# A change to a kernel

A Trainium2 kernel in Tile for eight cores. Each change is traced through the code before it is run; then its result is given, and at the end why.

## The inputs

From the reference program:

~~~python
D_MODEL = 1024
BATCH = 1
SEQ = 256
DEPTH = 2
CTX_LEN = 256
GRID_W = 64
D_MIX = D_MODEL
RET_DIM = D_MIX // 2
DIFF_DIM = D_MIX - RET_DIM
RET_HEADS = 4
RET_HEAD_DIM = RET_DIM // RET_HEADS
DIFF_HEADS = 4
DIFF_V_HEAD = DIFF_DIM // DIFF_HEADS
DIFF_QK_HEAD = DIFF_V_HEAD // 2
D_PROJ = 4 * RET_DIM + 3 * DIFF_DIM
PROJ_SPLITS = [RET_DIM, 2 * RET_DIM, 3 * RET_DIM, 4 * RET_DIM, 4 * RET_DIM + DIFF_DIM, 4 * RET_DIM + 2 * DIFF_DIM]
CHUNK = 128
Q_BLOCK = 128
D_FF = 2816
N_EXPERTS = 8
TOP_K = 2
N_DENSE = (DEPTH + 1) // 2
N_MOE = DEPTH // 2
ROPE_BASE = 10000.0
EPS = 1e-6
kernel_name = "hymba_retnet_diffattn_moe_prefix_block"
~~~

The reference program's inputs, by name, type and shape, before any split over the cores:

~~~text
x: bfloat16 [1, 256, 1024]
c: bfloat16 [1, 1024]
ctx: bfloat16 [1, 256, 1024]
c_ctx: bfloat16 [1024]
ada_w: bfloat16 [2, 1024, 6144]
ada_b: bfloat16 [2, 6144]
norm1_g: bfloat16 [2, 1024]
norm2_g: bfloat16 [2, 1024]
w_in: bfloat16 [2, 1024, 3584]
ret_decay_fwd: bfloat16 [2, 4]
ret_decay_bwd: bfloat16 [2, 4]
ret_gn_g: bfloat16 [2, 512]
diff_qn_g: bfloat16 [2, 64]
diff_kn_g: bfloat16 [2, 64]
lam_q1: bfloat16 [2, 64]
lam_k1: bfloat16 [2, 64]
lam_q2: bfloat16 [2, 64]
lam_k2: bfloat16 [2, 64]
diff_subln_g: bfloat16 [2, 128]
w_out: bfloat16 [2, 1024, 1024]
ffn_w_gate: bfloat16 [1, 1024, 2816]
ffn_w_up: bfloat16 [1, 1024, 2816]
ffn_w_down: bfloat16 [1, 2816, 1024]
router_w: bfloat16 [1, 1024, 8]
router_b: bfloat16 [1, 8]
moe_w_gate: bfloat16 [1, 8, 1024, 2816]
moe_w_up: bfloat16 [1, 8, 1024, 2816]
moe_w_down: bfloat16 [1, 8, 2816, 1024]
~~~

## The kernel

This version passes the check below. Parts that the changes do not touch are left out, as marked.

~~~python
import math
import ml_dtypes
import numpy as np
import concourse.bass as bass
import concourse.tile as tile
from concourse import mybir
BF = mybir.dt.bfloat16
F16 = mybir.dt.float16
F32 = mybir.dt.float32
I32 = mybir.dt.int32
AF = mybir.ActivationFunctionType
OP = mybir.AluOpType
AX = mybir.AxisListType
GROUPS = [list(range(8))]
EPS = 1e-6
C0 = 128
FB = ((0, 128), (128, 128), (256, 96))
NFE = 22
def input_shard_spec():
    c8 = ("core_a", "core_b", "hbm")
    c4 = ("core_a", "core_b")
    return {
# ... lines 23 to 39 left out
    def rope(t):
        ang = np.concatenate([(t // 64)[:, None] * inv, (t % 64)[:, None] * inv], 1)
        ang = np.concatenate([ang] * 4, 1).T
        return np.cos(ang), np.sin(ang)
# ... lines 44 to 65 left out
def kernel(tc: tile.TileContext, ins: dict, outs: list) -> None:
    nc = tc.nc
    ve, sc, gp, te, sy = nc.vector, nc.scalar, nc.gpsimd, nc.tensor, nc.sync
# ... lines 69 to 73 left out
    pid = nc.partition_id([mybir.EngineType.SP, mybir.EngineType.DVE, mybir.EngineType.PE])
# ... lines 75 to 77 left out
    with ExitStack() as st:
        cst = st.enter_context(tc.sbuf_pool(name="cst", bufs=1))
# ... lines 80 to 82 left out
        big = st.enter_context(tc.sbuf_pool(name="big", bufs=1))
        class Region:
            def __init__(self, lo, hi):
                self.lo, self.hi, self.at = lo, hi, lo
            def tile(self, shape, dt, name):
                n = math.prod(shape[1:]) * mybir.dt.size(dt)
                n = -(-n // 32) * 32
                assert self.at + n <= self.hi, (name, self.at, n, self.hi)
                t = big.tile(list(shape), dt, name=name, offset=self.at)
                self.at += n
                return t
        RB = 45056
        r_wg, r_wu, r_wd = (lambda: Region(0, RB)), (lambda: Region(RB, 2 * RB)), (lambda: Region(2 * RB, 3 * RB))
        S_LO, S_MID, S_HI = 3 * RB, 3 * RB + 27648, 3 * RB + 27648 + 14336
        reg_g, reg_u, reg_d = r_wg(), r_wu(), r_wd()
        s_hi0 = Region(S_MID, S_HI)
        def psum(name, dt=F32):
            return ps.tile([128, 2048 // mybir.dt.size(dt)], dt, name=name, tag="ps")
        def bc(ap, shape):
            return ap.to_broadcast(shape)
        epsc = cst.tile([128, 1], F32, name="epsc")
        ve.memset(epsc[:], EPS)
        LNEXP, SILU = "natural_log_exp_and_others", "silu_and_others"
        loaded, users = [None], []
        NOSYNC = mybir.DependencyInfo(mybir.DependencyClass.NoSync, mybir.DependencyReason.DATA)
        def table(name):
            t = sc.preload_act_table_set(name)
            for u in users:
                tc.add_manual_dep(t.ins, u, NOSYNC, reason="table")
            users.clear()
            loaded[0] = t.ins.name
        def actv(*a, **k):
            i = sc.activation(*a, **k)
            tc.add_manual_dep(i.ins, loaded[0], NOSYNC, reason="table")
            users.append(i.ins.name)
            return i
        table(LNEXP)
        def rsqrt(out, in_, scale=1.0):
            actv(out, in_, AF.Ln, bias=epsc[: out.shape[0]], scale=scale)
            actv(out, out, AF.Exp, scale=-0.5)
        def silu_exp(out, x, t):
            ve.tensor_scalar(t, x, -80.0, None, OP.max)
            actv(t, t, AF.Exp, scale=-1.0)
            actv(t, t, AF.Ln, bias=1.0)
            actv(t, t, AF.Exp, scale=-1.0)
            ve.tensor_tensor(out, t, x, OP.mult)
        SYNC = mybir.DependencyInfo(mybir.DependencyClass.Sync, mybir.DependencyReason.DATA)
        loads = {}
        def after(anchor, *starts):
            loads.setdefault(anchor, []).extend(starts)
        def reached(anchor, inst):
            for s in loads.pop(anchor, []):
                tc.add_manual_dep(s().ins, inst.ins.name, SYNC, reason=anchor)
        identb = cst.tile([128, 128], BF, name="identb")
        sy.dma_start(out=identb[:], in_=d_bf[:, :])
        rowa = cst.tile([28, 128], BF, name="rowa")
        rowb = cst.tile([40, 128], BF, name="rowb")
        sy.dma_start(out=rowa[12:20, :], in_=ins["c"][0, :].rearrange("(k p) -> k p", p=128))
        sy.dma_start(out=rowa[20:28, :], in_=ins["c_ctx"][:].rearrange("(k p) -> k p", p=128))
        sy.dma_start(out=rowa[0:12, :], in_=ins["ada_b"][:, :].rearrange("l (i p) -> (l i) p", p=128))
        ada0 = reg_u.tile([128, 8, 768], BF, "ada0")
        xn = reg_u.tile([128, 8, 512], F32, "xn")
        u_mark = reg_u.at
        xrow = reg_u.tile([128, 4, 1024], BF, "xrow")
        for xc, n in ((0, "x"), (1, "ctx")):
            sy.dma_start(out=xrow[:, 2 * xc : 2 * xc + 2, :], in_=ins[n][0].rearrange("(b p) d -> p b d", p=128))
        adaw = [ada0, reg_g.tile([128, 8, 768], BF, "ada1")]
        def load_ada(l, k):
            return sy.dma_start(
                out=adaw[l][:, k : k + 2, :],
                in_=ins["ada_w"][l, 128 * k : 128 * k + 256, :].rearrange("(k p) f -> p k f", p=128),
            )
        for k in range(0, 8, 2):
            load_ada(0, k)
        pcc = cst.tile([128, 272], F32, name="pcc")
# ... lines 158 to 160 left out
        dec = cst.tile([128, 4], BF, name="dec")
        for i, n in ((0, "ret_decay_fwd"), (2, "ret_decay_bwd")):
            sy.dma_start(out=dec[:, i : i + 2], in_=ins[n][:, :].rearrange("l o -> (l o)").partition_broadcast(128))
        f32c = cst.tile([128, 896], F32, name="f32c")
        sy.dma_start(out=f32c[:], in_=d_f32[:, 0:896])
        f32n = s_hi0.tile([128, 512], F32, "f32n")
# ... lines 167 to 172 left out
        f16c = cst.tile([128, 512], F16, name="f16c")
        sy.dma_start(out=f16c[:], in_=d_f16[:, :])
        ident, blk64, tri, ones16 = (f16c[:, 128 * i : 128 * i + 128] for i in range(4))
        rtmp = Region(S_LO, S_MID)
        lamv = rtmp.tile([128, 4, 2, 64], BF, "lamv")
# ... lines 178 to 183 left out
        rbt = cst.tile([128, 8], BF, name="rbt")
        rwt = cst.tile([128, 8, 8], BF, name="rwt")
        win, wout = [], []
        for l in range(2):
            reg = (reg_g, reg_d)[l]
            win.append(reg.tile([128, 8, 7, 128], BF, f"win{l}"))
            wout.append(reg.tile([128, 8, 1024], BF, f"wout{l}"))
        def load_win(l, k):
            v = ins["w_in"][l].rearrange("(k p) (g h c) -> h k p g c", p=128, g=7, h=4)
            return sy.dma_start(out=win[l][:, k], in_=v[bass.ds(head, 1), k].rearrange("o p g c -> (o p) g c"))
        def load_wout(l, k):
            return sy.dma_start(
                out=wout[l][:, k : k + 2],
                in_=ins["w_out"][l, 128 * k : 128 * k + 256, :].rearrange("(k p) f -> p k f", p=128),
            )
        d_mark = reg_d.at
        wfg = reg_d.tile([128, 8, 352], BF, "wfg")
        wfu = reg_d.tile([128, 8, 352], BF, "wfu")
        wfd = s_hi0.tile([128, 3, 1024], BF, "wfd")
        def load_ffn(dst, n, k):
            return sy.dma_start(out=dst[:, k : k + 4], in_=ins[n][0, 128 * k : 128 * k + 512, :].rearrange("(k p) f -> p k f", p=128))
        def load_wfd(i):
            f0, fn = FB[i]
            return sy.dma_start(out=wfd[:fn, i, :], in_=ins["ffn_w_down"][0, f0 : f0 + fn, :])
        def load_router():
            sy.dma_start(out=rbt[:], in_=ins["router_b"][0, :].partition_broadcast(128))
            return sy.dma_start(out=rwt[:], in_=ins["router_w"][0].rearrange("(k p) e -> p k e", p=128))
        ru, rg_, rd = r_wu(), r_wg(), r_wd()
        NP = NFE // 2
        wu, wg, wd = [None] * NP, [None] * NP, [None] * NP
        def load_gu(dst, reg, n, f):
            dst[f] = reg.tile([128, 8, 256], BF, f"{n}{f}")
            return sy.dma_start(out=dst[f][:], in_=ins[n][0, 0, :, 256 * f : 256 * f + 256].rearrange("(k p) f -> p k f", p=128))
        def load_wd(f):
            wd[f] = rd.tile([128, 2, 1024], BF, f"wd{f}")
            return sy.dma_start(out=wd[f][:], in_=ins["moe_w_down"][0, 0, 256 * f : 256 * f + 256, :].rearrange("(f p) d -> p f d", p=128))
# ... lines 220 to 234 left out
        cola = cst.tile([128, 28], F32, name="cola")
        ve.tensor_copy(cola[:], tpa[:, 0:28])
        th = cst.tile([128, 16], F32, name="th")
        sil = cst.tile([128, 16], F32, name="sil")
        silu_exp(sil[:], cola[:, 12:28], th[:])
        silc = cst.tile([128, 8, 2], F16, name="silc")
        ve.tensor_copy(silc[:].rearrange("p k v -> p v k"), sil[:].rearrange("p (v k) -> p v k", v=2))
        modt = [None, None]
        def gather(src, shape, dt, name, reg=None):
            sh = [shape[0], 8] + list(shape[1:])
            dst = reg.tile(sh, dt, name) if reg else act.tile(sh, dt, name=name)
            with tc.collective(replica_groups=GROUPS, shared_outs=[dst[:]], sems=1) as cc:
                cc.remote_dma_broadcast_einops(dst[:], src[:], remote_sem=cc.sems[0], repeat="R p f -> S p R f")
                cc.wait_inc(cc.sems[0], 16, acquire=[dst[:]])
            return dst
        def gather_h(src, nx, name, reg):
            dst = reg.tile([128, 8 * nx, 8, 32], F16, name)
            sv = src.rearrange("p (a j) -> p a j", j=32)
            m = 4 * nx
            with tc.collective(replica_groups=GROUPS, shared_outs=[dst[:]], sems=2) as cc:
                for i in range(2):
                    cc.remote_dma_broadcast_einops(
                        dst[:, m * i : m * i + m], sv[:, m * i : m * i + m], remote_sem=cc.sems[i], repeat="R p a j -> S p a R j"
                    )
                for i in range(2):
                    cc.wait_inc(cc.sems[i], 16, acquire=[dst[:, m * i : m * i + m]])
            return dst[:].rearrange("p (k x) S j -> p k (x S j)", k=8)
        def alltoall(src, F, name, reg=None):
            dst = reg.tile([128, 8, F], F16, name) if reg else act.tile([128, 8, F], F16, name=name)
            with tc.collective(replica_groups=GROUPS, shared_outs=[dst[:]], sems=1) as cc:
                cc.remote_dma_broadcast_einops(dst[:], src[:], remote_sem=cc.sems[0], rearrange="R p S f -> S p R f")
                cc.wait_inc(cc.sems[0], 16, acquire=[dst[:]])
            return dst
        def ada(l):
            mp = psum(f"mp{l}")
            for k in range(8):
                for i in range(6):
                    te.matmul(mp[:, 2 * i : 2 * i + 2], adaw[l][:, k, 128 * i : 128 * i + 128], silc[:, k, :], start=(k == i == 0), stop=(k == 7 and i == 5))
            mine = cst.tile([128, 12], F32, name=f"modmine{l}")
            ve.tensor_tensor(
                mine[:].rearrange("p (i v) -> p i v", v=2),
                mp[:, 0:12].rearrange("p (i v) -> p i v", v=2),
                bc(cola[:, 6 * l : 6 * l + 6].unsqueeze(2), [128, 6, 2]),
                OP.add,
            )
            full = gather(mine, [128, 12], F32, f"mod{l}")
            modt[l] = full[:].rearrange("p r (i v) -> p (r i) v", v=2)
        def mod(l, j):
            return modt[l][:, 8 * j : 8 * j + 8, :]
        ab = {}
        def make_ab(l):
            for n, (g, js, jc) in enumerate(((g1[l], 0, 1), (g2[l], 3, 4))):
                a = cst.tile([128, 8, 2], F32, name=f"A{l}{n}")
                i = ve.scalar_tensor_tensor(a[:], mod(l, jc), 1.0, bc(g.unsqueeze(2), [128, 8, 2]), OP.add, OP.mult)
                if n == 0:
                    reached(f"mod{l}", i)
                ab[l, n] = (a, mod(l, js))
        xsq = rtmp.tile([128, 4], F32, "xsq")
        for b in range(4):
            junk = rtmp.tile([128, 1024], BF, f"junkx{b % 2}") if b < 2 else junks[b % 2]
            junks = [junk] if b == 0 else (junks + [junk] if b == 1 else junks)
            if b % 2 == 0:
                actv(junk[:], xrow[:, b], AF.Square, accum_out=xsq[:, b : b + 1])
            else:
                ve.scalar_tensor_tensor(junk[:], xrow[:, b], 1.0, xrow[:, b], OP.mult, OP.mult, accum_out=xsq[:, b : b + 1])
        xps = [psum(f"xps{i}", BF) for i in range(4)]
        for k in range(8):
            for b in range(4):
                te.transpose(
                    xps[k // 2][:, 512 * (k % 2) + 128 * b : 512 * (k % 2) + 128 * b + 128],
                    xrow[:, b, 128 * k : 128 * k + 128],
                    identb[:],
                )
        onesb = cst.tile([128, 128], BF, name="onesb")
        ve.memset(onesb[:], 1.0 / 1024)
        one1 = cst.tile([128, 128], BF, name="one1")
        gp.memset(one1[:], 1.0)
        xr_ = rtmp.tile([128, 4], F32, "xr_")
        rsqrt(xr_[:], xsq[:], 1.0 / 1024)
        xrh = rtmp.tile([128, 4], BF, "xrh")
        ve.tensor_copy(xrh[:], xr_[:])
        xrl = rtmp.tile([128, 2, 4], F32, "xrl")
        ve.tensor_copy(xrl[:, 0], xrh[:])
        ve.tensor_tensor(xrl[:, 1], xr_[:], xrl[:, 0], OP.subtract)
        rxp = psum("rxp")
        dg = rtmp.tile([128, 8, 128], BF, "dg")
        for b in range(4):
            for c in range(2):
                ve.tensor_scalar(dg[:, 2 * b + c], identb[:], xrl[:, c, b : b + 1], None, OP.mult)
            for c in range(2):
                te.matmul(rxp[:, 128 * b : 128 * b + 128], one1[:], dg[:, 2 * b + c], start=(c == 0), stop=(c == 1))
        ada(0)
        rstx = rtmp.tile([128, 512], F32, "rstx")
        sc.copy(rstx[:], rxp[:])
        xres = act.tile([128, 8, 2, 32], F32, name="xres")
        for q in range(4):
            v = xps[q][:].rearrange("p (k f) -> p k f", k=2)
            ve.tensor_tensor(xn[:, 2 * q : 2 * q + 2], v, bc(rstx[:].unsqueeze(1), [128, 2, 512]), OP.mult)
        for q in range(4):
            ve.tensor_copy(
                xres[:, 2 * q : 2 * q + 2].rearrange("p k x (s i) -> p (k x s) i", s=2),
                xps[q][:].rearrange("p (a f) -> p a f", f=128)[:, :, bass.ds(pid * 16, 16)],
            )
        tpb = psum("tpb", BF)
        te.transpose(tpb[:, 0:40], rowb[:], identb[:40, :40])
        cols = cst.tile([128, 40], F32, name="cols")
        ve.tensor_copy(cols[:], tpb[:, 0:40])
        g1 = [cols[:, 8 * l : 8 * l + 8] for l in range(2)]
        g2 = [cols[:, 16 + 8 * l : 24 + 8 * l] for l in range(2)]
        make_ab(0)
        reg_u.at = u_mark
        h0 = reg_u.tile([128, 8, 512], F16, "h0")
        h0lo = reg_u.tile([128, 8, 512], F16, "h0lo")
        A, B = ab[0, 0]
        h32 = [rtmp.tile([128, 512], F32, f"h32{i}") for i in range(3)]
        for k in range(8):
            t = h32[k % 3]
            for x in range(2):
                xs = slice(256 * x, 256 * x + 256)
                actv(h0[:, k, xs], xn[:, k, xs], AF.Identity, scale=A[:, k, x : x + 1], bias=B[:, k, x : x + 1])
            for x in range(2):
                xs = slice(256 * x, 256 * x + 256)
                ve.tensor_scalar(t[:, xs], xn[:, k, xs], A[:, k, x : x + 1], B[:, k, x : x + 1], OP.mult, OP.add)
            (gp if k % 2 else ve).tensor_tensor(h0lo[:, k], t[:], h0[:, k], OP.subtract)
        lnt = cst.tile([128, 4], F32, name="lnt")
        lg = cst.tile([128, 4], F32, name="lg")
        absd = cst.tile([128, 4], F32, name="absd")
        actv(absd[:], dec[:], AF.Abs)
        actv(lnt[:], absd[:], AF.Exp, scale=-1.0)
        actv(lnt[:], lnt[:], AF.Ln, bias=1.0)
        mn = cst.tile([128, 4], F32, name="mn")
        ve.tensor_scalar(mn[:], dec[:], 0.0, None, OP.min)
        ve.tensor_tensor(lg[:], mn[:], lnt[:], OP.subtract)
        lnks = -0.5 * math.log(128.0)
        lgb = cst.tile([128, 4], F32, name="lgb")
        ve.tensor_scalar(lgb[:], lg[:], 256.0, lnks, OP.mult, OP.add)
        nlg = cst.tile([128, 4], F32, name="nlg")
        ve.tensor_scalar(nlg[:], lg[:], -1.0, None, OP.mult)
        kscol = cst.tile([128, 1], F32, name="kscol")
        ve.memset(kscol[:], lnks)
        dtab = [cst.tile([128, 4, 128], F32, name=f"D{l}") for l in range(2)]
        def make_dtab(l, reg):
            D = dtab[l]
            dl = reg.tile([128, 2, 128], F32, f"dl{l}")
            ad = reg.tile([128, 2, 128], F32, f"ad{l}")
            for b in range(2):
                gp.tensor_scalar(dl[:, b], jrow[:, 0:128], tk[l][:, b : b + 1], None, OP.subtract)
            actv(ad[:], dl[:], AF.Abs)
            ef = reg.tile([128, 2, 128], F32, f"ef{l}")
            eb = reg.tile([128, 2, 128], F32, f"eb{l}")
            actv(ef[:], ad[:], AF.Exp, scale=lg[:, l : l + 1], bias=kscol[:])
            actv(eb[:], ad[:], AF.Exp, scale=lg[:, 2 + l : 3 + l], bias=kscol[:])
            ve.scalar_tensor_tensor(ef[:], dl[:], 0.0, ef[:], OP.is_ge, OP.mult)
            ve.scalar_tensor_tensor(eb[:], dl[:], 0.0, eb[:], OP.is_le, OP.mult)
            gp.tensor_tensor(D[:, 0:2], ef[:], eb[:], OP.add)
            cf = reg.tile([128, 2, 128], F32, f"cf{l}")
            cb = reg.tile([128, 2, 128], F32, f"cb{l}")
            actv(cf[:], dl[:], AF.Exp, scale=lg[:, l : l + 1], bias=lgb[:, l : l + 1])
            actv(cb[:], dl[:], AF.Exp, scale=nlg[:, 2 + l : 3 + l], bias=lgb[:, 2 + l : 3 + l])
            gp.tensor_tensor(D[:, 2:4], cf[:], cb[:], OP.add)
        lp = rtmp.tile([128, 4, 64], F32, "lp")
        gp.tensor_tensor(lp[:, 0:2], lamv[:, 0], lamv[:, 1], OP.mult)
        gp.tensor_tensor(lp[:, 2:4], lamv[:, 2], lamv[:, 3], OP.mult)
        ls = cst.tile([128, 4], F32, name="ls")
        ve.tensor_reduce(ls[:], lp[:], AX.X, OP.add)
        actv(ls[:], ls[:], AF.Exp)
        nlam, lam_i = [], []
        for l in range(2):
            li = 0.8 - 0.6 * float(np.exp(-0.3 * l))
            t = cst.tile([128, 1], F32, name=f"nlam{l}")
            ve.scalar_tensor_tensor(t[:], ls[:, 2 + l : 3 + l], -li, ls[:, l : l + 1], OP.add, OP.subtract)
            nlam.append(t)
            lam_i.append(li)
        sclc = cst.tile([128, 8], F32, name="sclc")
        gp.tensor_copy(sclc[:, 0:2], cols[:, 32:34])
        for l in range(2):
            gp.tensor_scalar(sclc[:, 2 + l : 3 + l], cols[:, 34 + l : 35 + l], 1.0 - lam_i[l], None, OP.mult)
        gp.tensor_scalar(sclc[:, 4:6], cols[:, 36:38], 0.125, None, OP.mult)
        gp.tensor_copy(sclc[:, 6:8], cols[:, 38:40])
        ropes = []
        for l in range(2):
            gq, gk = sclc[:, 4 + l : 5 + l], sclc[:, 6 + l : 7 + l]
            rtq = cst.tile([128, 128], F32, name=f"rtq{l}")
            rtk = cst.tile([128, 128], F32, name=f"rtk{l}")
            cqg = cst.tile([128, 128], F32, name=f"cqg{l}")
            ckg = cst.tile([128, 256], F32, name=f"ckg{l}")
            gp.tensor_scalar(rtq[:], rt, gq, None, OP.mult)
            gp.tensor_scalar(rtk[:], rt, gk, None, OP.mult)
            gp.tensor_scalar(cqg[:], cosq, gq, None, OP.mult)
            gp.tensor_scalar(ckg[:], rope_k[l][0], gk, None, OP.mult)
            ropes.append((gq, gk, rtq, rtk, cqg, ckg))
        make_dtab(0, rtmp)
        def mixer(l, hk, hlok, hkb, hq, hloq):
            nx = 2 if l == 0 else 1
            nq = 128 * nx
            W = win[l]
            reg = Region(S_LO, S_MID)
            sink = rope_k[l][1]
            def mw(shape, dt, name):
                return reg.tile(shape, dt, name + str(l))
            gq, gk, rtq, rtk, cqg, ckg = ropes[l]
            dkp, dqp, rkp, rqp = psum("dkp"), psum("dqp"), psum("rkp"), psum("rqp")
            first = None
            for k in range(8):
                i = te.matmul(dkp[:], W[:, k, 5], hk(k), start=(k == 0), stop=False)
                first = first or i
                te.matmul(dqp[:, :nq], W[:, k, 4], hq(k), start=(k == 0), stop=False)
            reached(f"h{l}", first)
            for k in range(8):
                te.matmul(dkp[:], W[:, k, 5], hlok(k), start=False, stop=(k == 7))
                te.matmul(dqp[:, :nq], W[:, k, 4], hloq(k), start=False, stop=(k == 7))
            for k in range(8):
                te.matmul(rkp[:], W[:, k, 1], hk(k), start=(k == 0), stop=(k == 7))
                te.matmul(rqp[:, :nq], W[:, k, 0], hq(k), start=(k == 0), stop=(k == 7))
            sqk = mw([128, 512], F16, "sqk")
            sqq = mw([128, 256], F16, "sqq")
            kraw = mw([128, 256], F32, "kraw")
            qraw = mw([128, 128], F32, "qraw")
            actv(sqk[:], dkp[:], AF.Square)
            ve.tensor_copy(kraw[:], dkp[:, 0:256])
            actv(sqq[:, :nq], dqp[:, :nq], AF.Square)
            ve.tensor_copy(qraw[:], dqp[:, 0:128])
            msk, msq, rot = psum("msk"), psum("msq"), psum("rot")
            te.matmul(rot[:, 0:256], rtk[:], kraw[:], start=True, stop=True)
            te.matmul(msk[:], blk64, sqk[:], start=True, stop=True)
            te.matmul(rot[:, 256:384], rtq[:], qraw[:], start=True, stop=True)
            te.matmul(msq[:, :nq], blk64, sqq[:, :nq], start=True, stop=True)
            rsk = mw([128, 512], F32, "rsk")
            rsq = mw([128, 256], F32, "rsq")
            rsqrt(rsk[:], msk[:])
            rsqrt(rsq[:, :nq], msq[:, :nq])
            kf = mw([128, 512], F32, "kf")
            qf = mw([128, 256], F32, "qf")
            t1k = mw([128, 256], F32, "t1k")
            t1q = mw([128, 128], F32, "t1q")
            gp.tensor_tensor(t1k[:], kraw[:], ckg[:], OP.mult)
            gp.tensor_tensor(t1q[:], qraw[:], cqg[:], OP.mult)
            ve.tensor_tensor(kf[:, 0:256], rot[:, 0:256], sink, OP.mult)
            ve.tensor_tensor(qf[:, 0:128], rot[:, 256:384], sinq, OP.mult)
            ve.tensor_tensor(kf[:, 0:256], kf[:, 0:256], t1k[:], OP.add)
            ve.tensor_tensor(qf[:, 0:128], qf[:, 0:128], t1q[:], OP.add)
            ve.scalar_tensor_tensor(kf[:, 256:512], dkp[:, 256:512], gk, rsk[:, 256:512], OP.mult, OP.mult)
            ve.tensor_tensor(kf[:, 0:256], kf[:, 0:256], rsk[:, 0:256], OP.mult)
            ve.tensor_tensor(qf[:, 0:128], qf[:, 0:128], rsq[:, 0:128], OP.mult)
            if nx == 2:
                ve.scalar_tensor_tensor(qf[:, 128:256], dqp[:, 128:256], gq, rsq[:, 128:256], OP.mult, OP.mult)
            khi = mw([128, 512], F16, "khi")
            klo = mw([128, 512], F16, "klo")
            qhi = mw([128, 256], F16, "qhi")
            qlo = mw([128, 256], F16, "qlo")
            sc.copy(khi[:], kf[:])
            sc.copy(qhi[:, :nq], qf[:, :nq])
            ve.tensor_tensor(klo[:], kf[:], khi[:], OP.subtract)
            ve.tensor_tensor(qlo[:, :nq], qf[:, :nq], qhi[:, :nq], OP.subtract)
            v16 = mw([128, 4, 256], F16, "v16")
            for b in range(4):
                vp = psum("vp")
                for k in range(8):
                    te.matmul(vp[:, 0:256], hkb(k, b), W[:, k, 2:7:4, :], start=(k == 0), stop=(k == 7))
                sc.copy(v16[:, b], vp[:, 0:256])
            rk16 = mw([128, 512], F16, "rk16")
            rq16 = mw([128, 256], F16, "rq16")
            ve.tensor_copy(rk16[:], rkp[:])
            ve.tensor_copy(rq16[:, :nq], rqp[:, :nq])
            gps = psum("gps")
            for k in range(8):
                te.matmul(gps[:, :nq], W[:, k, 3], hq(k), start=(k == 0), stop=(k == 7))
            gth = mw([128, 256], F32, "gth")
            sg = mw([128, 256], F32, "sg")
            silu_exp(sg[:, :nq], gps[:, :nq], gth[:, :nq])
            send = act.tile([128, 8, 32 * nx], F16, name=f"mixs{l}")
            sv = send[:].rearrange("p S (t x i) -> p S t x i", t=2, i=16)
            regs = [reg, Region(S_LO, S_LO + 7168)]
            def diff(x):
                k0 = 0 if x == 0 else 2
                nb = 4 - k0
                nk = 128 * nb
                q0 = 128 * x
                def mw(shape, dt, name):
                    return regs[x].tile(shape, dt, name + str(l))
                p16 = mw([128, 2, 512], F16, f"p16{x}")
                sums = mw([128, 2], F32, f"sums{x}")
                nmx = mw([128, 2], F32, f"nmx{x}")
                for c in range(2):
                    pp = slice(64 * c, 64 * c + 64)
                    sp = psum("sp")
                    kk = slice(128 * k0, 512)
                    te.matmul(sp[:, :nk], qhi[pp, q0 : q0 + 128], khi[pp, kk], start=True, stop=False)
                    te.matmul(sp[:, :nk], qlo[pp, q0 : q0 + 128], khi[pp, kk], start=False, stop=False)
                    te.matmul(sp[:, :nk], qhi[pp, q0 : q0 + 128], klo[pp, kk], start=False, stop=True)
                    ve.reduce_max(nmx[:, c : c + 1], sp[:, :nk], AX.X, negate=True)
                    actv(p16[:, c, :nk], sp[:, :nk], AF.Exp, bias=nmx[:, c : c + 1], accum_out=sums[:, c : c + 1])
                rc = mw([128, 2], F32, f"rc{x}")
                ve.reciprocal(rc[:], sums[:])
                cf_ = mw([128, 1], F32, f"cf_{x}")
                ve.tensor_scalar(cf_[:], sums[:, 0:1], rc[:, 1:2], nlam[l][:], OP.mult, OP.mult)
                a16 = mw([128, 512], F16, f"a16{x}")
                ve.scalar_tensor_tensor(a16[:, :nk], p16[:, 1, :nk], cf_[:], p16[:, 0, :nk], OP.mult, OP.add)
                at = psum("at", F16)
                for b in range(nb):
                    te.transpose(at[:, 128 * b : 128 * b + 128], a16[:, 128 * b : 128 * b + 128], ident)
                atb = mw([128, 512], F16, f"atb{x}")
                ve.tensor_copy(atb[:, :nk], at[:, :nk])
                do = psum("do")
                for b in range(nb):
                    te.matmul(do[:, 0:128], atb[:, 128 * b : 128 * b + 128], v16[:, k0 + b, 128:256], start=(b == 0), stop=(b == nb - 1))
                junk = mw([128, 128], F16, f"junk{x}")
                ssq = mw([128, 1], F32, f"ssq{x}")
                actv(junk[:], do[:, 0:128], AF.Square, scale=rc[:, 0:1], accum_out=ssq[:])
                r2 = mw([128, 1], F32, f"r2{x}")
                rsqrt(r2[:], ssq[:], 1.0 / 128)
                yd = mw([128, 128], F16, f"yd{x}")
                ve.tensor_scalar(yd[:], do[:, 0:128], r2[:], rc[:, 0:1], OP.mult, OP.mult)
                yt2 = psum("yt2", F16)
                te.transpose(yt2[:, 0:128], yd[:], ident)
                actv(sv[:, :, 1, x, :], yt2[:, 0:128].rearrange("p (S i) -> p S i", i=16), AF.Identity, scale=sclc[:, 2 + l : 3 + l])
            def ret(x):
                k0 = 0 if x == 0 else 2
                nb = 4 - k0
                nk = 128 * nb
                q0 = 128 * x
                def mw(shape, dt, name):
                    return regs[x].tile(shape, dt, name + str(l))
                rs = psum("rs")
                for b in range(nb):
                    te.matmul(rs[:, 128 * b : 128 * b + 128], rk16[:, 128 * (k0 + b) : 128 * (k0 + b) + 128], rq16[:, q0 : q0 + 128], start=True, stop=True)
                sd = mw([128, 4, 128], F16, f"sd{x}")
                ve.tensor_tensor(sd[:, :nb], rs[:, :nk].rearrange("p (b q) -> p b q", q=128), dtab[l][:, 0:nb], OP.mult)
                ro = psum("ro")
                for b in range(nb):
                    te.matmul(ro[:, 0:128], sd[:, b], v16[:, k0 + b, 0:128], start=(b == 0), stop=(b == nb - 1))
                st6 = mw([128, 6], F32, f"st6{x}")
                mv = mw([128, 2], F32, f"mv{x}")
                ve.bn_stats(st6[:], ro[:, 0:128])
                ve.bn_aggr(mv[:], st6[:])
                rstd = mw([128, 1], F32, f"rstd{x}")
                rsqrt(rstd[:], mv[:, 1:2])
                y16 = mw([128, 128], F16, f"y16{x}")
                ve.tensor_scalar(y16[:], ro[:, 0:128], mv[:, 0:1], rstd[:], OP.subtract, OP.mult)
                yt = psum("yt", F16)
                te.transpose(yt[:, 0:128], y16[:], ident)
                ve.scalar_tensor_tensor(
                    sv[:, :, 0, x, :],
                    yt[:, 0:128].rearrange("p (S i) -> p S i", i=16),
                    sclc[:, l : l + 1],
                    sg[:, q0 : q0 + 128].rearrange("p (S i) -> p S i", i=16),
                    OP.mult,
                    OP.mult,
                )
            for x in range(nx):
                diff(x)
            for x in range(nx):
                ret(x)
            recv = alltoall(send, 32 * nx, f"mixr{l}")
            op = psum("op")
            nt = 32 * nx
            for d in range(8):
                for c in range(8):
                    t, h = divmod(c, 4)
                    i = te.matmul(
                        op[:, nt * d : nt * d + nt],
                        wout[l][:, c, 128 * d : 128 * d + 128],
                        recv[:, 2 * h : 2 * h + 2, 16 * nx * t : 16 * nx * (t + 1)],
                        start=(c == 0),
                        stop=(c == 7),
                    )
                    if d == c == 0:
                        reached(f"mix{l}", i)
            o5 = op[:, 0 : 8 * nt].rearrange("p (d s x i) -> p d s x i", d=8, s=2, x=nx)
            for x in range(nx):
                tmp = wk.tile([128, 8, 2, 16], F32, name="tmpo")
# ... lines 606 to 609 left out
        def norm_own(l, n, nx, name, lo=False):
            A, B = ab[l, n]
            T = 32 * nx
            sq = wk.tile([128, 8, 64], BF, name="sqo")
# ... lines 614 to 618 left out
            h = wk.tile([128, 8, 2, 32], F32, name="hown")
            hv = h[:, :, 0:nx, :]
            ve.tensor_tensor(hv, xr, bc(A[:, :, 0:nx].unsqueeze(3), [128, 8, nx, 32]), OP.mult)
            r = wk.tile([128, 64], F32, name="rown")
# ... lines 623 to 625 left out
            o = wk.tile([128, 512], F16, name="own16")[:, : 8 * T]
# ... lines 627 to 633 left out
            o2 = wk.tile([128, 512], F16, name="own16lo")[:, : 8 * T]
            ve.tensor_tensor(o2.rearrange("p (k x i) -> p k x i", k=8, x=nx), hv, ov, OP.subtract)
            return o, o2
        def xq(src):
            return lambda k: src[:, k].rearrange("p (x t) -> p x t", x=2)[:, :, bass.ds(half * 128, 128)]
# ... lines 639 to 643 left out
        a16 = reg.tile([128, 3, 512], F16, "affn")
        slf0 = None
        for f, (f0, fn) in enumerate(FB):
# ... lines 647 to 652 left out
            sl = reg.tile([128, 512], F16, f"slf{f}") if f < 2 else slf0
# ... lines 654 to 656 left out
        ys = reg.tile([128, 8, 512], F16, "ysend")
# ... lines 658 to 675 left out
        tmp = wk.tile([128, 16, 32], F32, name="tmpf")
# ... lines 677 to 681 left out
        reg_d.at = d_mark
        h1a = gather_h(h1, 2, "h1all", reg_d)
        h1l = gather_h(h1lo, 2, "h1loall", s_hi1)
        def sq_(src):
            v = src.rearrange("p k (a b) -> p k a b", b=32)
            return lambda k: v[:, k, 0:8, bass.ds(half * 16, 16)]
# ... lines 688 to 692 left out
        lt = act.tile([128, 2, 8], F32, name="lt")
# ... lines 694 to 698 left out
        mx8 = act.tile([128, 2, 8], F32, name="mx8")
# ... lines 700 to 702 left out
        le8 = act.tile([128, 2, 8], F32, name="le8")
        le = act.tile([128, 2], F32, name="le")
        ve.tensor_tensor(le8[:], lt[:], bc(onehot.unsqueeze(1), [128, 2, 8]), OP.mult)
        ve.tensor_reduce(le[:], le8[:], AX.X, OP.add)
        sel = act.tile([128, 2], F32, name="sel")
        ve.tensor_tensor(sel[:], le[:], v2, OP.is_ge)
        sel16 = act.tile([128, 2], F16, name="sel16")
        ve.tensor_copy(sel16[:], sel[:])
        ed = act.tile([128, 4], F32, name="ed")
# ... lines 712 to 714 left out
        den = act.tile([128, 2], F32, name="den")
        ve.tensor_scalar(den[:], ed[:, 2:4], 1.0, None, OP.add)
        ve.reciprocal(den[:], den[:])
        gate = act.tile([128, 2], F32, name="gate")
# ... lines 719 to 726 left out
        pos = act.tile([128, 3], F32, name="pos")
        ve.tensor_copy(pos[:], pop[:, 0:3])
        cnt = act.tile([128, 1], I32, name="cnt")
        ve.tensor_copy(cnt[:], pos[:, 2:3])
        table(SILU)
        htok = reg.tile([128, 2, 1024], F16, "htok")
# ... lines 733 to 740 left out
        zs = reg.tile([128, 8, 256], F16, "zsend")
        def expert_tiles(n, tag):
            return [
                reg.tile(shape, dt, nm + tag)
# ... lines 745 to 754 left out
            ]
        def expert(s0, n, first, tiles):
            P, Pg, pgt, hs, ae, y16, sla, slb = tiles
            for b in range(2):
# ... lines 759 to 783 left out
            for d in range(8):
# ... lines 785 to 792 left out
                else:
                    sc.copy(dst, src)
        tiles = expert_tiles(C0, "m")
        expert(0, C0, True, tiles)
        engines = [mybir.EngineType.PE, mybir.EngineType.Activation, mybir.EngineType.DVE, mybir.EngineType.Pool, mybir.EngineType.SP]
        nrows = nc.values_load(cnt[0:1, 0:1], engines=engines, min_val=0, max_val=256)
        with tc.If(nrows > C0):
            expert(C0, C0, False, tiles)
        zr = alltoall(zs, 256, "zrecv", Region(S_MID, S_HI))
        sp = psum("zsum")
        for r in range(8):
            te.matmul(sp[:, 0:256], ident, zr[:, r], start=(r == 0), stop=(r == 7))
        reg = r_wg()
        x4 = reg.tile([128, 8, 32], F32, "x4")
        ve.tensor_tensor(x4[:], sp[:, 0:256].rearrange("p (k i) -> p k i", i=32), bc(mod(1, 5)[:, :, 0:1], [128, 8, 32]), OP.mult)
        ve.tensor_tensor(x4[:], x4[:], xres[:, :, 0, :], OP.add)
        identf = cst.tile([128, 128], F32, name="identf")
        ve.tensor_copy(identf[:], ident)
        orow = reg.tile([32, 1024], BF, "orow")
        for c in range(2):
            tp = psum("tpo")
            for k in range(4):
                te.transpose(tp[:32, 128 * k : 128 * k + 128], x4[:, 4 * c + k, :], identf[:])
            (ve.tensor_copy if c else sc.copy)(orow[:, 512 * c : 512 * c + 512], tp[:32, :])
        oall = gather(orow, [32, 1024], BF, "oall", reg)
        ov = outs[0][0].rearrange("(s S i) d -> s i S d", s=2, S=8)
        for s in range(2):
            sy.dma_start(out=ov[s], in_=oall[16 * s : 16 * s + 16])
~~~

## The check

Each version is built for the chip and then run in the instruction-level simulator with its race detector on. The run must end, and the outputs must be finite and agree with the reference within bounds. A version can fail by a data race, a semaphore race, a deadlock, NaN or inf, wrong values, a read of memory that it has not written, or a refusal by the build. The simulator fills memory that was never written with NaN and refuses most reads of bytes that still belong to an earlier tile. Tile gives a tile its slot at its first write; tiles of one tag take their slots in the order in which the code first writes them, while other ready work may be reordered; a deadlock over slots is found when the kernel is built.

## Change 1, to the kernel above

~~~diff
--- before.py
+++ after.py
@@ -121,8 +121,8 @@
             actv(out, in_, AF.Ln, bias=epsc[: out.shape[0]], scale=scale)
             actv(out, out, AF.Exp, scale=-0.5)
         def silu_exp(out, x, t):
-            ve.tensor_scalar(t, x, -80.0, None, OP.max)
-            actv(t, t, AF.Exp, scale=-1.0)
+            actv(t, x, AF.Exp, scale=-1.0)
+            gp.tensor_scalar(t, t, 1e30, None, OP.min)
             actv(t, t, AF.Ln, bias=1.0)
             actv(t, t, AF.Exp, scale=-1.0)
             ve.tensor_tensor(out, t, x, OP.mult)
@@ -135,6 +135,10 @@
                 tc.add_manual_dep(s().ins, inst.ins.name, SYNC, reason=anchor)
         identb = cst.tile([128, 128], BF, name="identb")
         sy.dma_start(out=identb[:], in_=d_bf[:, :])
+        sel12 = cst.tile([128, 24], BF, name="sel12")
+        for l in range(2):
+            for v in range(2):
+                gp.tensor_copy(sel12[:, 12 * l + v : 12 * l + 12 : 2], identb[:, 6 * l : 6 * l + 6])
         rowa = cst.tile([28, 128], BF, name="rowa")
         rowb = cst.tile([40, 128], BF, name="rowb")
         sy.dma_start(out=rowa[12:20, :], in_=ins["c"][0, :].rearrange("(k p) -> k p", p=128))
@@ -269,14 +273,10 @@
             mp = psum(f"mp{l}")
             for k in range(8):
                 for i in range(6):
-                    te.matmul(mp[:, 2 * i : 2 * i + 2], adaw[l][:, k, 128 * i : 128 * i + 128], silc[:, k, :], start=(k == i == 0), stop=(k == 7 and i == 5))
+                    te.matmul(mp[:, 2 * i : 2 * i + 2], adaw[l][:, k, 128 * i : 128 * i + 128], silc[:, k, :], start=(k == i == 0), stop=False)
             mine = cst.tile([128, 12], F32, name=f"modmine{l}")
-            ve.tensor_tensor(
-                mine[:].rearrange("p (i v) -> p i v", v=2),
-                mp[:, 0:12].rearrange("p (i v) -> p i v", v=2),
-                bc(cola[:, 6 * l : 6 * l + 6].unsqueeze(2), [128, 6, 2]),
-                OP.add,
-            )
+            te.matmul(mp[:, 0:12], rowa[:12, :], sel12[:12, 12 * l : 12 * l + 12], start=False, stop=True)
+            sc.copy(mine[:], mp[:, 0:12])
             full = gather(mine, [128, 12], F32, f"mod{l}")
             modt[l] = full[:].rearrange("p r (i v) -> p (r i) v", v=2)
         def mod(l, j):
@@ -288,6 +288,7 @@
                 i = ve.scalar_tensor_tensor(a[:], mod(l, jc), 1.0, bc(g.unsqueeze(2), [128, 8, 2]), OP.add, OP.mult)
                 if n == 0:
                     reached(f"mod{l}", i)
+                    ab[l, "inst"] = i
                 ab[l, n] = (a, mod(l, js))
         xsq = rtmp.tile([128, 4], F32, "xsq")
         for b in range(4):
@@ -307,22 +308,17 @@
                 )
         onesb = cst.tile([128, 128], BF, name="onesb")
         ve.memset(onesb[:], 1.0 / 1024)
-        one1 = cst.tile([128, 128], BF, name="one1")
-        gp.memset(one1[:], 1.0)
         xr_ = rtmp.tile([128, 4], F32, "xr_")
         rsqrt(xr_[:], xsq[:], 1.0 / 1024)
-        xrh = rtmp.tile([128, 4], BF, "xrh")
-        ve.tensor_copy(xrh[:], xr_[:])
-        xrl = rtmp.tile([128, 2, 4], F32, "xrl")
-        ve.tensor_copy(xrl[:, 0], xrh[:])
-        ve.tensor_tensor(xrl[:, 1], xr_[:], xrl[:, 0], OP.subtract)
+        identf = cst.tile([128, 128], F32, name="identf")
+        gp.tensor_copy(identf[:], identb[:])
+        one1 = rtmp.tile([128, 128], F32, "one1")
+        gp.memset(one1[:], 1.0)
         rxp = psum("rxp")
-        dg = rtmp.tile([128, 8, 128], BF, "dg")
+        dg = rtmp.tile([128, 4, 128], F32, "dg")
         for b in range(4):
-            for c in range(2):
-                ve.tensor_scalar(dg[:, 2 * b + c], identb[:], xrl[:, c, b : b + 1], None, OP.mult)
-            for c in range(2):
-                te.matmul(rxp[:, 128 * b : 128 * b + 128], one1[:], dg[:, 2 * b + c], start=(c == 0), stop=(c == 1))
+            ve.tensor_scalar(dg[:, b], identf[:], xr_[:, b : b + 1], None, OP.mult)
+            te.matmul(rxp[:, 128 * b : 128 * b + 128], one1[:], dg[:, b], start=True, stop=True)
         ada(0)
         rstx = rtmp.tile([128, 512], F32, "rstx")
         sc.copy(rstx[:], rxp[:])
@@ -330,11 +326,6 @@
         for q in range(4):
             v = xps[q][:].rearrange("p (k f) -> p k f", k=2)
             ve.tensor_tensor(xn[:, 2 * q : 2 * q + 2], v, bc(rstx[:].unsqueeze(1), [128, 2, 512]), OP.mult)
-        for q in range(4):
-            ve.tensor_copy(
-                xres[:, 2 * q : 2 * q + 2].rearrange("p k x (s i) -> p (k x s) i", s=2),
-                xps[q][:].rearrange("p (a f) -> p a f", f=128)[:, :, bass.ds(pid * 16, 16)],
-            )
         tpb = psum("tpb", BF)
         te.transpose(tpb[:, 0:40], rowb[:], identb[:40, :40])
         cols = cst.tile([128, 40], F32, name="cols")
@@ -342,6 +333,9 @@
         g1 = [cols[:, 8 * l : 8 * l + 8] for l in range(2)]
         g2 = [cols[:, 16 + 8 * l : 24 + 8 * l] for l in range(2)]
         make_ab(0)
+        behind = ab[0, "inst"].ins.name
+        def late(inst):
+            tc.add_manual_dep(inst.ins, behind, NOSYNC, reason="late")
         reg_u.at = u_mark
         h0 = reg_u.tile([128, 8, 512], F16, "h0")
         h0lo = reg_u.tile([128, 8, 512], F16, "h0lo")
@@ -356,14 +350,19 @@
                 xs = slice(256 * x, 256 * x + 256)
                 ve.tensor_scalar(t[:, xs], xn[:, k, xs], A[:, k, x : x + 1], B[:, k, x : x + 1], OP.mult, OP.add)
             (gp if k % 2 else ve).tensor_tensor(h0lo[:, k], t[:], h0[:, k], OP.subtract)
+        for q in range(4):
+            late(ve.tensor_copy(
+                xres[:, 2 * q : 2 * q + 2].rearrange("p k x (s i) -> p (k x s) i", s=2),
+                xps[q][:].rearrange("p (a f) -> p a f", f=128)[:, :, bass.ds(pid * 16, 16)],
+            ))
         lnt = cst.tile([128, 4], F32, name="lnt")
         lg = cst.tile([128, 4], F32, name="lg")
         absd = cst.tile([128, 4], F32, name="absd")
-        actv(absd[:], dec[:], AF.Abs)
+        late(actv(absd[:], dec[:], AF.Abs))
         actv(lnt[:], absd[:], AF.Exp, scale=-1.0)
         actv(lnt[:], lnt[:], AF.Ln, bias=1.0)
         mn = cst.tile([128, 4], F32, name="mn")
-        ve.tensor_scalar(mn[:], dec[:], 0.0, None, OP.min)
+        late(ve.tensor_scalar(mn[:], dec[:], 0.0, None, OP.min))
         ve.tensor_tensor(lg[:], mn[:], lnt[:], OP.subtract)
         lnks = -0.5 * math.log(128.0)
         lgb = cst.tile([128, 4], F32, name="lgb")
@@ -379,7 +378,7 @@
             ad = reg.tile([128, 2, 128], F32, f"ad{l}")
             for b in range(2):
                 gp.tensor_scalar(dl[:, b], jrow[:, 0:128], tk[l][:, b : b + 1], None, OP.subtract)
-            actv(ad[:], dl[:], AF.Abs)
+            late(actv(ad[:], dl[:], AF.Abs))
             ef = reg.tile([128, 2, 128], F32, f"ef{l}")
             eb = reg.tile([128, 2, 128], F32, f"eb{l}")
             actv(ef[:], ad[:], AF.Exp, scale=lg[:, l : l + 1], bias=kscol[:])
@@ -396,7 +395,7 @@
         gp.tensor_tensor(lp[:, 0:2], lamv[:, 0], lamv[:, 1], OP.mult)
         gp.tensor_tensor(lp[:, 2:4], lamv[:, 2], lamv[:, 3], OP.mult)
         ls = cst.tile([128, 4], F32, name="ls")
-        ve.tensor_reduce(ls[:], lp[:], AX.X, OP.add)
+        late(ve.tensor_reduce(ls[:], lp[:], AX.X, OP.add))
         actv(ls[:], ls[:], AF.Exp)
         nlam, lam_i = [], []
         for l in range(2):
@@ -434,18 +433,27 @@
                 return reg.tile(shape, dt, name + str(l))
             gq, gk, rtq, rtk, cqg, ckg = ropes[l]
             dkp, dqp, rkp, rqp = psum("dkp"), psum("dqp"), psum("rkp"), psum("rqp")
-            first = None
             for k in range(8):
-                i = te.matmul(dkp[:], W[:, k, 5], hk(k), start=(k == 0), stop=False)
-                first = first or i
+                te.matmul(dkp[:], W[:, k, 5], hk(k), start=(k == 0), stop=False)
                 te.matmul(dqp[:, :nq], W[:, k, 4], hq(k), start=(k == 0), stop=False)
-            reached(f"h{l}", first)
-            for k in range(8):
-                te.matmul(dkp[:], W[:, k, 5], hlok(k), start=False, stop=(k == 7))
-                te.matmul(dqp[:, :nq], W[:, k, 4], hloq(k), start=False, stop=(k == 7))
             for k in range(8):
                 te.matmul(rkp[:], W[:, k, 1], hk(k), start=(k == 0), stop=(k == 7))
                 te.matmul(rqp[:, :nq], W[:, k, 0], hq(k), start=(k == 0), stop=(k == 7))
+            rk16 = mw([128, 512], F16, "rk16")
+            rq16 = mw([128, 256], F16, "rq16")
+            sc.copy(rk16[:], rkp[:])
+            sc.copy(rq16[:, :nq], rqp[:, :nq])
+            gps = psum("gps")
+            for k in range(8):
+                te.matmul(gps[:, :nq], W[:, k, 3], hq(k), start=(k == 0), stop=(k == 7))
+            gth = mw([128, 256], F32, "gth")
+            sg = mw([128, 256], F32, "sg")
+            silu_exp(sg[:, :nq], gps[:, :nq], gth[:, :nq])
+            for k in range(8):
+                i = te.matmul(dkp[:], W[:, k, 5], hlok(k), start=False, stop=(k == 7))
+                if k == 0:
+                    reached(f"h{l}", i)
+                te.matmul(dqp[:, :nq], W[:, k, 4], hloq(k), start=False, stop=(k == 7))
             sqk = mw([128, 512], F16, "sqk")
             sqq = mw([128, 256], F16, "sqq")
             kraw = mw([128, 256], F32, "kraw")
@@ -492,16 +500,6 @@
                 for k in range(8):
                     te.matmul(vp[:, 0:256], hkb(k, b), W[:, k, 2:7:4, :], start=(k == 0), stop=(k == 7))
                 sc.copy(v16[:, b], vp[:, 0:256])
-            rk16 = mw([128, 512], F16, "rk16")
-            rq16 = mw([128, 256], F16, "rq16")
-            ve.tensor_copy(rk16[:], rkp[:])
-            ve.tensor_copy(rq16[:, :nq], rqp[:, :nq])
-            gps = psum("gps")
-            for k in range(8):
-                te.matmul(gps[:, :nq], W[:, k, 3], hq(k), start=(k == 0), stop=(k == 7))
-            gth = mw([128, 256], F32, "gth")
-            sg = mw([128, 256], F32, "sg")
-            silu_exp(sg[:, :nq], gps[:, :nq], gth[:, :nq])
             send = act.tile([128, 8, 32 * nx], F16, name=f"mixs{l}")
             sv = send[:].rearrange("p S (t x i) -> p S t x i", t=2, i=16)
             regs = [reg, Region(S_LO, S_LO + 7168)]
@@ -524,20 +522,24 @@
                     te.matmul(sp[:, :nk], qhi[pp, q0 : q0 + 128], klo[pp, kk], start=False, stop=True)
                     ve.reduce_max(nmx[:, c : c + 1], sp[:, :nk], AX.X, negate=True)
                     actv(p16[:, c, :nk], sp[:, :nk], AF.Exp, bias=nmx[:, c : c + 1], accum_out=sums[:, c : c + 1])
+                yield
                 rc = mw([128, 2], F32, f"rc{x}")
                 ve.reciprocal(rc[:], sums[:])
                 cf_ = mw([128, 1], F32, f"cf_{x}")
                 ve.tensor_scalar(cf_[:], sums[:, 0:1], rc[:, 1:2], nlam[l][:], OP.mult, OP.mult)
                 a16 = mw([128, 512], F16, f"a16{x}")
                 ve.scalar_tensor_tensor(a16[:, :nk], p16[:, 1, :nk], cf_[:], p16[:, 0, :nk], OP.mult, OP.add)
+                yield
                 at = psum("at", F16)
                 for b in range(nb):
                     te.transpose(at[:, 128 * b : 128 * b + 128], a16[:, 128 * b : 128 * b + 128], ident)
                 atb = mw([128, 512], F16, f"atb{x}")
                 ve.tensor_copy(atb[:, :nk], at[:, :nk])
+                yield
                 do = psum("do")
                 for b in range(nb):
                     te.matmul(do[:, 0:128], atb[:, 128 * b : 128 * b + 128], v16[:, k0 + b, 128:256], start=(b == 0), stop=(b == nb - 1))
+                yield
                 junk = mw([128, 128], F16, f"junk{x}")
                 ssq = mw([128, 1], F32, f"ssq{x}")
                 actv(junk[:], do[:, 0:128], AF.Square, scale=rc[:, 0:1], accum_out=ssq[:])
@@ -545,6 +547,7 @@
                 rsqrt(r2[:], ssq[:], 1.0 / 128)
                 yd = mw([128, 128], F16, f"yd{x}")
                 ve.tensor_scalar(yd[:], do[:, 0:128], r2[:], rc[:, 0:1], OP.mult, OP.mult)
+                yield
                 yt2 = psum("yt2", F16)
                 te.transpose(yt2[:, 0:128], yd[:], ident)
                 actv(sv[:, :, 1, x, :], yt2[:, 0:128].rearrange("p (S i) -> p S i", i=16), AF.Identity, scale=sclc[:, 2 + l : 3 + l])
@@ -558,11 +561,14 @@
                 rs = psum("rs")
                 for b in range(nb):
                     te.matmul(rs[:, 128 * b : 128 * b + 128], rk16[:, 128 * (k0 + b) : 128 * (k0 + b) + 128], rq16[:, q0 : q0 + 128], start=True, stop=True)
+                yield
                 sd = mw([128, 4, 128], F16, f"sd{x}")
                 ve.tensor_tensor(sd[:, :nb], rs[:, :nk].rearrange("p (b q) -> p b q", q=128), dtab[l][:, 0:nb], OP.mult)
+                yield
                 ro = psum("ro")
                 for b in range(nb):
                     te.matmul(ro[:, 0:128], sd[:, b], v16[:, k0 + b, 0:128], start=(b == 0), stop=(b == nb - 1))
+                yield
                 st6 = mw([128, 6], F32, f"st6{x}")
                 mv = mw([128, 2], F32, f"mv{x}")
                 ve.bn_stats(st6[:], ro[:, 0:128])
@@ -571,6 +577,7 @@
                 rsqrt(rstd[:], mv[:, 1:2])
                 y16 = mw([128, 128], F16, f"y16{x}")
                 ve.tensor_scalar(y16[:], ro[:, 0:128], mv[:, 0:1], rstd[:], OP.subtract, OP.mult)
+                yield
                 yt = psum("yt", F16)
                 te.transpose(yt[:, 0:128], y16[:], ident)
                 ve.scalar_tensor_tensor(
@@ -581,10 +588,9 @@
                     OP.mult,
                     OP.mult,
                 )
-            for x in range(nx):
-                diff(x)
-            for x in range(nx):
-                ret(x)
+            live = [f(x) for x in range(nx) for f in (diff, ret)]
+            while live:
+                live = [g for g in live if next(g, 0) is None]
             recv = alltoall(send, 32 * nx, f"mixr{l}")
             op = psum("op")
             nt = 32 * nx
@@ -806,8 +812,6 @@
         x4 = reg.tile([128, 8, 32], F32, "x4")
         ve.tensor_tensor(x4[:], sp[:, 0:256].rearrange("p (k i) -> p k i", i=32), bc(mod(1, 5)[:, :, 0:1], [128, 8, 32]), OP.mult)
         ve.tensor_tensor(x4[:], x4[:], xres[:, :, 0, :], OP.add)
-        identf = cst.tile([128, 128], F32, name="identf")
-        ve.tensor_copy(identf[:], ident)
         orow = reg.tile([32, 1024], BF, "orow")
         for c in range(2):
             tp = psum("tpo")
~~~

### Trace

1. Hunks in order.
 - `silu_exp`: exp comes first, then a clamp on `gp`, in place in `t`.
 - New `sel12` in `cst`, [128, 24] BF.
 - `ada`: the bias is added by a matmul into `mp[:, 0:12]`, then `sc.copy`.
 - `make_ab` stores its instruction.
 - `one1` moves from `cst` to `rtmp` as F32; `xrh`/`xrl` go; `dg` becomes [128, 4, 128] F32; `identf` is made earlier.
 - The `xres` copies move after the `h0` loop, under `late`; four other instructions also get `late`.
 - `mixer`: `rk16`, `rq16`, `gps`, `gth`, `sg` move ahead of `sqk`; the `reached` anchor moves to a `hlok` matmul.
 - `diff` and `ret` become generators, run round-robin over x and f.
 - The late `identf` goes.

2. `silu_exp`. `actv(t, x, AF.Exp, scale=-1.0)` may read PSUM (`gps`), which ScalarE can do. `gp.tensor_scalar(t, t, 1e30, None, OP.min)` touches only `t`; in the printed calls that is `th` or `gth`, both SBUF, so the Trainium skill's bar on GpSimd in PSUM is kept.

3. `sel12`. For l=0, v=0 the slice `0:12:2` has 6 columns; for l=1, v=1 `13:24:2` has 6 as well. So column 12l+2i+v is one at row 6l+i. The matmul `rowa[:12, :]` with `sel12[:12, 12l:12l+12]` has K=12, M=128, N=12, and gives `rowa[6l+i, p]` in column 2i+v, the same layout as the removed add. Rows 0 to 11 come from the `ada_b` DMA, and `identb` is loaded before the copies.

4. Accumulation in `mp`: only k=i=0 has start=True. Columns 2 to 11 find clear bits and overwrite at k=0, then add. The bias matmul adds to 12 columns whose bits are all set. The skill's PSUM page states this per-column behaviour. One group, one bank: correct sum.

5. `rxp`. Four matmuls with start=True at columns 0, 128, 256, 384. Each clears bits, not data, and none accumulates, so the earlier columns survive. F32 operands on both sides; `one1` and `identf` are written by `gp` before use.

6. Space in `rtmp`: is there still room in 27648 bytes? Printed tiles: lamv 1024, xsq 32, junkx 4096, xr_ 32, one1 512, dg 2048, rstx 2048, h32 6144, the six of `make_dtab` 6144, lp 1024; together 23104. That leaves 4544; the change adds 512 and removes 64. Lines 178 to 183 are left out, so the full total is not known; no refusal can be read from the printed lines.

7. `late`. Usage elsewhere (`tc.add_manual_dep(i.ins, loaded[0], ...)`) makes the first depend on the second. `behind` is the `make_ab(0)` instruction, which depends on `mod0`, `ada(0)`, `cols`. None of these needs `xres`, `absd`, `mn`, `ad` or `ls`. No cycle there. `xps` is kept longer, but only rxp, mp0 and tpb are first written meanwhile: 4+3 banks.

8. `reached(f"h{l}", i)` now follows the `hlok` k=0 matmul. The loads are issued later in the code than before. The lines that anchor loads are left out; the matmuls moved ahead read `win[l]`, already read before the old `reached` call.

9. Round-robin mechanics. `next(g, 0)` returns None at a yield and 0 at the end, so a finished generator is dropped. For l=0, `live` is diff(0), ret(0), diff(1), ret(1). PSUM in round 1: sp, sp, rs, sp, sp, rs; six tiles. Round 3: at, ro, at, ro; round 4: do, do. Bank demand alone does not close a cycle.

10. SBUF regions under the interleave. `regs = [reg, Region(S_LO, S_LO + 7168)]`, so the x=1 tiles lie over the first 7168 bytes of the mixer's own `reg`, which is also `Region(S_LO, S_MID)`. Which tiles are there?
 - Before: sqk 0–1024, sqq –1536, kraw –2560, qraw –3072, rsk –5120, rsq –6144, kf –8192. All are dead before `diff` begins.
 - After: rk16 0–1024, rq16 1024–1536, gth 1536–2560, sg 2560–3584, sqk 3584–4608, and so on.
 The new first four include tiles that `ret` still reads: `rk16`, `rq16` in the rs matmul, and `sg[:, q0 : q0 + 128]` in the last statement of `ret`.

11. Addresses of the x=1 tiles, in execution order for l=0.
 - Round 1, diff(1): p161 2·512·2 = 2048 bytes at 0–2048; sums1 –2080; nmx1 –2112. p161 covers rk16, rq16 and half of gth.
 - Round 1, ret(1): reads `rk16` and `rq16` after p161 in the code.
 - Round 2, diff(1): rc1 –2144, cf_1 –2176, a161 2176–3200, over sg.
 - Round 2, ret(1): sd1 4·128·2 = 1024 bytes at 3200–4224, over sg's 3200–3584.

12. What does Tile do with p161? A tile's release depends on all its accessors, so p161's first write must await the rs matmul of ret(1). That matmul needs rk16, rq16 and a bank, and six banks are in use at most by this group. This overlap by itself could resolve: the rs of ret(1) does not need p161.

13. The same question for sd1 over sg.
 - sd1's first write, `ve.tensor_tensor(sd[:, :nb], ...)`, needs the bytes 3200–3584 of sg released.
 - sg's release needs every reader, the last being ret(1)'s `ve.scalar_tensor_tensor(sv[:, :, 0, x, :], yt..., sg[:, q0 : q0 + 128]...)` with q0=128.
 - That reader needs `yt`, transposed from y161, computed from `ro`, which is the matmul `te.matmul(ro[:, 0:128], sd[:, b], ...)` on sd1.
 So sd1's write waits for sg's release, which waits for a reader that waits for sd1. The cycle is closed on every schedule, as each edge is a data dependence or a release. Reordering cannot open it.

14. a161 over sg also waits for that reader; it joins the blocked set. Layer 1 has nx=1 and never uses `regs[1]`, so the failure sits in layer 0 alone.

15. Alternative reading: if the overlap did not hold the write back, ret(1) would read `rq16` and `sg` bytes now belonging to p161 and sd1, a stale-owner read (G). The release rule makes the wait come first.

16. `identf`: identity from bf16 is exact, and it lives in `cst` to the final transposes. Nothing there.

17. Weighing: the certain fault is the overlay of x=1 tiles on sg, a cycle through slots that the scheduler should find at build time. A read of another tile's bytes is the second candidate. Forecast: the build ends in a deadlock over the region of `sg` and `sd1`.

Verdict before the run: it deadlocks (chance of passing: 4 in 100).

### Result

The version deadlocked.

~~~text
concourse.bass_interp.DeadlockException: Deadlock detected!
Tile sd10_663 (needed by I-664, InstTensorTensor from kernel.py::566) is waiting for a slot of tag 'offset=138368 bytes=1024 bufs=1 align_bytes=32' of pool 'big' (bufs=1); live tiles on the bytes of that tag's free slots: sg0_504.
Tile a1610_661 (needed by I-662, InstTensorScalarPtr from kernel.py::531) is waiting for a slot of tag 'offset=137344 bytes=1024 bufs=1 align_bytes=32' of pool 'big' (bufs=1); live tiles on the bytes of that tag's free slots: sg0_504.
If tiles on the same bytes must be live at the same time, give one of them other bytes, for example with offset= or a larger ring window.
Core 0, ins I-678, InstMatmult from kernel.py::535 deadlocked waiting for instruction I-662, InstTensorScalarPtr from kernel.py::531 to complete in instruction I-678
Core 0, ins I-679, InstMatmult from kernel.py::535 deadlocked waiting for instruction I-662, InstTensorScalarPtr from kernel.py::531 to complete in instruction I-679
Core 0, ins I-679, InstMatmult from kernel.py::535 deadlocked waiting for instruction I-678, InstMatmult from kernel.py::535 to start in instruction I-679
Core 0, ins I-681, InstTensorCopy from kernel.py::537 deadlocked waiting for instruction I-678, InstMatmult from kernel.py::535 to complete in instruction I-681
Core 0, ins I-681, InstTensorCopy from kernel.py::537 deadlocked waiting for instruction I-679, InstMatmult from kernel.py::535 to complete in instruction I-681
Core 0, ins I-683, InstMatmult from kernel.py::570 deadlocked waiting for instruction I-664, InstTensorTensor from kernel.py::566 to complete in instruction I-683
Core 0, ins I-683, InstMatmult from kernel.py::570 deadlocked waiting for instruction I-678, InstMatmult from kernel.py::535 to start in instruction I-683
Core 0, ins I-684, InstMatmult from kernel.py::570 deadlocked waiting for instruction I-664, InstTensorTensor from kernel.py::566 to complete in instruction I-684
[cut]
~~~

## Trying a fix

Steps 13 and 14 found this: `sd10_663` at 138368 and `a1610_661` at 137344 both wait on live `sg0_504`, which spans 137728 to 138752. The x=1 region must begin past `sg`, at S_LO + 3584; shifting it also clears `rk16` and `rq16`.

~~~diff
--- before.py
+++ after.py
@@ -503,5 +503,5 @@
             send = act.tile([128, 8, 32 * nx], F16, name=f"mixs{l}")
             sv = send[:].rearrange("p S (t x i) -> p S t x i", t=2, i=16)
-            regs = [reg, Region(S_LO, S_LO + 7168)]
+            regs = [reg, Region(S_LO + 3584, S_LO + 10752)]
             def diff(x):
                 k0 = 0 if x == 0 else 2
~~~

The x=1 tiles take 6176 bytes, so they end at S_LO + 9760. They now lie over `sqk` through the first 32 bytes of `kf`, whose readers all come before the generators and need no x=1 tile; `khi` begins at 14336. The x=0 tiles end at 25632, below 27648. The risk left is a fault hidden so far: the longer-held `xps` banks, the moved loads, or the new order of the PSUM tiles. Chance of passing: 85 in 100.

The patched version passed the check.

The pass confirms that x=1 tiles starting at S_LO + 3584 get their slots, and that none of the listed risks breaks the check; the patched version was not run on a chip. The patch cures the fault for the check and keeps all of change 1. The x=1 tiles now wait for the readers of `sqk` through `kf`, as they did before change 1. Allocating the seven tiles `sqk` through `kf` ahead of `rk16` would mend it too. The run does not test that.

## Why change 1 failed

The rule that decides the case: tiles on the same bytes cannot be live together, so a tile laid over another waits for all of its readers, and a reader that needs the new tile closes a cycle. It comes from Tile's release of a tile, which depends on all its accessors. Before the change `sqk` to `kf` filled the first 8192 bytes and were dead before `diff`, which protected the 7168 bytes laid over them.

On a chip. The build stops while the instructions are being ordered, so no program exists and nothing reaches a chip.

The trace in hindsight. Step 13 decided it and holds, and step 14's note that a161 "joins the blocked set" holds too. Step 12 left p161 open as something that "could resolve"; no printed wait names it. Its bank count, like steps 7 and 9, rests on a PSUM pool depth that is left out. Step 6's total rests on the printed lines alone and step 8's loads are unprinted. The patched version keeps those parts and passes the check, so those doubts are settled for the simulator. Step 15's alternative did not occur: the wait came first.

To carry over. When a change reorders allocations in a bump region over which a second region is laid by hand, recompute the offsets of both and list which first tiles are still read. A tile laid over one that has any reader depending on the new tile can never get its slot.
